# A change to a kernel

A Trainium2 kernel in Tile. Each change is traced through the code before it is run; then its result is given, and at the end why.

## The inputs

From the reference program:

~~~python
D_MODEL = 1024
BATCH = 1
SEQ = 512
DEPTH = 2
N_A = DEPTH // 2
N_B = DEPTH - N_A
POOL_WINDOWS = (2, 4, 8, 16)
N_POOL_GROUPS = len(POOL_WINDOWS)
GROUP_CH = D_MODEL // N_POOL_GROUPS
HEAD_DIM = 64
N_Q_HEADS = D_MODEL // HEAD_DIM
N_KV_HEADS = 4
Q_PER_KV = N_Q_HEADS // N_KV_HEADS
WINDOW = 128
BLOCK = 128
ROPE_THETA = 10000.0
ATTN_SCALE = 1.0 / math.sqrt(HEAD_DIM)
NEG_INF = -1e30
D_FF = 2816
CONV_WIDTH = 3
RMS_EPS = 1e-6
N_MIXERS = 2
N_A_LAYERS = (DEPTH + 1) // 2
N_B_LAYERS = DEPTH // 2
NORM_EPS = 1e-5
D_FF_2 = 4 * D_MODEL
N_MOD = 6
S5_WIDTH = D_MODEL
S5_GROUP = 16
S5_GROUPS = S5_WIDTH // S5_GROUP
S5_STATE = 64
S5_CHUNK = 128
S5_DT_MIN = 0.001
S5_DT_MAX = 0.1
M2_D_INNER = 2 * D_MODEL
M2_HEADDIM = 64
M2_HEADS = M2_D_INNER // M2_HEADDIM
M2_GROUPS = 4
M2_HPG = M2_HEADS // M2_GROUPS
M2_STATE = 128
M2_CONV = 4
M2_CHUNK = 128
M2_CONV_DIM = M2_D_INNER + 2 * M2_GROUPS * M2_STATE
M2_IN_DIM = M2_D_INNER + M2_CONV_DIM + M2_HEADS
M2_DT_MIN = 0.001
def setup_inputs(seed=0):
    out = dict(first_inputs(seed))
    for name, value in second_inputs(seed + 1).items():
        if name != "x":
            out[name + "_2"] = value
    return out
def setup_inputs(seed=0):
    import zlib
    import numpy as np
    out = dict(_drawn_inputs(seed))
    spreads = {}
    factors = {'ffn_conv_b': 3.481,
     'norm_mix_g_2': 5.718,
     'norm_mlp_g_2': 3.869,
     's5_lambda_re_2': 64.0,
     's5_lambda_im_2': 64.0,
     's5_log_dt_2': 64.0,
     's5_b_re_2': 64.0,
     's5_b_im_2': 64.0,
     's5_c_re_2': 64.0,
     's5_c_im_2': 64.0,
     's5_b_glu_2': 8.0,
     'm2_conv_b_2': 43.194,
     'm2_d_2': 52.16,
     'm2_norm_g_2': 25.917}
    for name, (base, spread) in spreads.items():
        noise = np.random.default_rng([zlib.crc32(name.encode()), seed]).standard_normal(out[name].shape)
        drawn = base * np.exp(spread * noise) if base else spread * noise
        out[name] = jnp.asarray(drawn.astype(out[name].dtype))
    for name, factor in factors.items():
        out[name] = (out[name] * factor).astype(out[name].dtype)
    return out
~~~

## The kernel

This version passes the check below. Parts that the changes do not touch are left out, as marked.

~~~python
import math
from contextlib import ExitStack, contextmanager
import numpy as np
import concourse.bass as bass
import concourse.tile as tile
from concourse import mybir
from concourse._compat import with_exitstack
from concourse.masks import make_identity
F32 = mybir.dt.float32
F32R = mybir.dt.float32r
BF16 = mybir.dt.bfloat16
I32 = mybir.dt.int32
# ... lines 13 to 17 left out
P = 128
# ... lines 19 to 21 left out
KD = D // P
# ... lines 23 to 31 left out
FH, MH, SH = 0, 2, 2
# ... lines 33 to 47 left out
def net_kernel(ctx: ExitStack, tc: tile.TileContext, I: dict, out: bass.AP, parts=ALL):
    nc = tc.nc
    V, A, G, T = nc.vector, nc.scalar, nc.gpsimd, nc.tensor
    cst = ctx.enter_context(tc.tile_pool(name="cst", bufs=1))
    xp = ctx.enter_context(tc.tile_pool(name="xp", bufs=1))
    wp = ctx.enter_context(tc.tile_pool(name="wp", bufs=4))
# ... lines 54 to 59 left out
    def nm(s):
        uid[0] += 1
        return f"{s}_{uid[0]}"
    def at(s="a", dt=F32):
# ... lines 64 to 68 left out
    def psmm():
        return psm.tile([P, 512], F32, tag="mm", name=nm("mm"))
# ... lines 71 to 86 left out
    nrow = sum(n for _, n in VECS)
# ... lines 88 to 93 left out
    def load_vecs(tiles):
# ... lines 95 to 110 left out
        def turn():
            for t0, t1, rt in rows:
                pt = psmm()
                T.transpose(pt[:, :t1 - t0], rt[:t1 - t0, :], ident[:t1 - t0, :t1 - t0])
                ins = V.tensor_copy(vec[:, t0:t1], pt[:, :t1 - t0])
            return ins
# ... lines 117 to 125 left out
    def load_x():
        with tc.tile_pool(name="xld", bufs=4) as xld:
# ... lines 128 to 133 left out
            for k in range(KD):
                pt = psmm()
                for t in range(4):
                    T.transpose(pt[:, t * P:(t + 1) * P], xt[t][:, k * P:(k + 1) * P], ident)
                V.tensor_copy(xT[k], pt)
    def wchunk(src, perm=False, gain=None, small=False, later=None):
        _, a, b = src.shape
        n = a * b
        st = wp.tile([P, WC], F32, tag="ws", bufs=3, name=nm("ws"))
# ... lines 143 to 145 left out
            hi = wp.tile([P, WC], F32R, tag="wh", name=nm("wh"))
# ... lines 147 to 170 left out
    def mm3(ps, wh, wl, xh, xl, first, last):
        T.matmul(ps, wh, xh, start=first, stop=False)
        T.matmul(ps, wh, xl, start=False, stop=False)
        return T.matmul(ps, wl, xh, start=False, stop=last).ins
    def mm_chunk(ps, ch, q, xh, xl, nk, span):
        wh, wl, k0, n = ch
        qs, ts = slice(q * P, (q + 1) * P), slice(*span)
        for k in range(n):
            ins = mm3(ps, wh[:, k, qs], wl[:, k, qs], xh[k0 + k][:, ts], xl[k0 + k][:, ts],
                      k0 + k == 0, k0 + k == nk - 1)
        return ins
    def project(W, k0, nk, c0, tiles, xh, xl, evac, **kw):
        for n in range(tiles[0], tiles[1], 2):
            ps = [psmm(), psmm()]
# ... lines 185 to 189 left out
    class Held:
# ... lines 191 to 206 left out
        def run(self, hf, xh, xl, evac):
            for i, (W, k0, nk, c0, apart, kw) in enumerate(self.runs):
                if i not in self.ch:
                    self.load_run(i)
                ps, nq = psmm(), kw.get("ncol", 256) // P
# ... lines 212 to 216 left out
    class Norm:
# ... lines 218 to 235 left out
        def rs(self, span, eps, out=None):
# ... lines 237 to 240 left out
            for j in range(nb):
                for i, acc in enumerate(accs):
                    T.matmul(ps[:, j * P:(j + 1) * P], acc[:, a + j * P:a + (j + 1) * P], ones,
# ... lines 244 to 254 left out
            for j in range(nb):
                T.matmul(p2[:, j * P:(j + 1) * P], ones, dg[:, j * P:(j + 1) * P], start=True, stop=True)
# ... lines 257 to 259 left out
    def split_to(hi, lo, src, span):
        ts = slice(*span)
        hi_ = A.activation(hi[:, ts], src, AF.Copy)
        recent["split"] = hi_.ins
        return hi_, V.tensor_tensor(lo[:, ts], src, f(hi[:, ts]), ALU.subtract)
    class Line:
        def __init__(self):
            self.last = {}
        def __call__(self, ins):
            i = ins.ins
# ... lines 270 to 274 left out
    def staged(stages, lags):
        line = Line()
        for i in range(KD + max(lags)):
            for st, lag in zip(stages, lags):
                if 0 <= i - lag < KD:
                    ins = st(i - lag)
                    if ins is not None:
                        line(ins)
# ... lines 283 to 286 left out
    def warm_sqrt(after):
        with tc.issue_after(after):
            A.activation(cst.tile([P, 1], F32, tag="warm", name=nm("warm")), eps2, AF.Sqrt)
    @contextmanager
    def behind(instructions):
        with ExitStack() as stack:
            for ins in instructions:
                stack.enter_context(tc.issue_after(ins))
            yield
    class PreNorm:
# ... lines 297 to 307 left out
        def run(self, span):
            if self.h is None:
                self.h = [(ht(), ht()) for _ in range(KD)]
            ts = slice(*span)
            rs = self.norm.rs(span, self.eps)
            i, m, _ = self.modulate
# ... lines 314 to 328 left out
    class PreScale(PreNorm):
        late = True
        def __init__(self, norm, eps, gain=None):
            self.norm, self.eps, self.gain = norm, eps, gain
            self.h = [(ht(), ht()) for _ in range(KD)]
# ... lines 334 to 380 left out
    def vecmat(pool, W, ncb, col, done):
        def total(parts, cb):
            ps = psn.tile([P, 512], F32, tag="n", name=nm("pn"))
            for j in range(3):
                for q in range(4):
                    T.matmul(ps[:, 4 * q + j:4 * q + j + 1], parts[j][:, q * P:(q + 1) * P], one16,
# ... lines 387 to 426 left out
    def s5_tables(pool, dr):
        pr, pi = (pool.tile([P, 9, 64], F32, name=nm("s5k")) for _ in range(2))
        cr, ci = (pool.tile([P, 64], F32, name=nm("s5k")) for _ in range(2))
# ... lines 430 to 433 left out
        vr, vi = (at("s5v").rearrange("p (t g) -> p t g", t=8) for _ in range(2))
# ... lines 435 to 437 left out
        buf = [at("s5buf") for _ in range(6)]
        mats = s5_mats(pool, dr, pr, pi, vr, vi, cr, ci, sg, buf[3:])
        next(mats)
        for n in range(8):
            s5_phasors(dr, n, step, sg, buf)
            yield
            for _ in range(3):
# ... lines 445 to 447 left out
    def s5_powers(pool, dr, pr, pi, cr, ci, sg, step):
        def sm(name):
            return pool.tile([P, 64], F32, name=nm(name))
        pp = bgps[0]()
        lam = []
        for src in (I["s5_lambda_re_2"], I["s5_lambda_im_2"]):
# ... lines 454 to 456 left out
            T.transpose(pp[:, :64], t.rearrange("g e p -> g (e p)"), ident[:64, :64])
            o = sm("lamT")
            V.tensor_copy(o, pp[:, :64])
# ... lines 460 to 518 left out
        for _ in range(3):
# ... lines 520 to 529 left out
        ct, si = (b.rearrange("p (g c) -> p g c", g=8) for b in buf[:2])
# ... lines 531 to 547 left out
    def s5_mats(pool, dr, pr, pi, vr, vi, cr, ci, sg, buf):
# ... lines 549 to 571 left out
        for gb in range(8):
# ... lines 573 to 575 left out
            for e in range(2):
                T.transpose(pc[:, e * P:(e + 1) * P], cs[:, e].rearrange("r a p -> r (a p)"), ident)
# ... lines 578 to 614 left out
    def s5_store(pool, dr, gb, hf, cp, vp, b0, dg):
        g4 = slice(8 * gb + 4 * hf, 8 * gb + 4 * hf + 4)
        o4 = slice(4 * hf, 4 * hf + 4)
        c4, vt = tt("c4").rearrange("p (g h t) -> p g h t", g=4, h=16), tt("vt")
# ... lines 619 to 622 left out
        pv, pk = bgps[0](), bgps[0]()
        for g in range(4):
            T.transpose(pv[:, g * P:(g + 1) * P], vp[:, g].rearrange("p s h -> p (s h)"), ident)
            T.matmul(pk[:16, g * P:(g + 1) * P], b0[:, 4 * hf + g, :],
                     cp[:, g, :8, :].rearrange("p t h -> p (t h)"), start=True, stop=True)
        A.activation(vt, pv, AF.Copy)
        nc.scalar.dma_start(tab4(0), vt.rearrange("p (g j) -> p g j", g=4))
# ... lines 630 to 668 left out
    bgps = [psmm]
    def pool_layer(fp):
        ft, sq, dh, dl, ch, xt, xr, band = [], Norm(), [], [], [], [], [], []
        S_ = {}
        ss = fp.tile([P, 8], F32, name="ss")
        rs = fp.tile([P, 4], F32, name="rstm")
        def start():
            A.activation(rs[:, 0:1], eps1, AF.Sqrt)
            src = I["x"].rearrange("b (t p) d -> (b t) p d", p=P)
            for t in range(4):
                a = [at("xld") for _ in range(2)]
# ... lines 680 to 703 left out
        def banded(hf):
# ... lines 705 to 730 left out
            for k in range(KD):
                B = band[k // 2]
                kq = slice((k % 4) * P, (k % 4) * P + P)
                ps = psmm()
                for j in range(2):
                    t = 2 * hf + j
                    o = ps[:, j * P:(j + 1) * P]
                    T.matmul(o, xr[t][k // 4][:, kq], B[:, 2 if t == 0 else 0, :], start=True, stop=t == 0)
                    if t:
                        T.matmul(o, xr[t - 1][k // 4][:, kq], B[:, 1, :], start=False, stop=True)
                    pe = T.transpose(ps[:, 256 + j * P:256 + (j + 1) * P], xt[t][k // 4][:, kq], ident).ins
# ... lines 742 to 745 left out
                last = [A.activation(hi, ps[:, :256], AF.Copy, scale=vc("mix_pre_g", k)).ins,
                        V.scalar_tensor_tensor(lo, ps[:, :256], vc("mix_pre_g", k), f(hi), ALU.mult, ALU.subtract).ins]
# ... lines 748 to 756 left out
        def tail_(hf, nxt):
# ... lines 758 to 760 left out
            for n in range(0, KD, 2):
                ps = psmm()
# ... lines 763 to 783 left out
    def ffn_layer(l, phases, late=None):
        win, wout = I["ffn_w_in"][l], I["ffn_w_out"][l]
        S_ = {"ah": [], "al": [], "ft": [], "sq": Norm()}
# ... lines 787 to 798 left out
        def glu(j, ug, uv):
# ... lines 800 to 805 left out
            S_["split"], _ = split_to(hi, lo, tv, FULL)
# ... lines 807 to 828 left out
        def body_():
            hh, hl = S_["pre"].hi, S_["pre"].lo
            bg[0](3)
            for ph, (j0, j1) in enumerate(phases):
                if ph == len(phases) - 1 and late is not None:
                    late()
                for j in range(j0 if ph else len(hd.runs) // 2 * 2, j1, 2):
                    un = S_["un"]
                    pp = {(i, q): psmm() for i in range(2) if (2 + i, 0) not in un for q in range(2)}
                    src = {i: chunks(win, 0, KD, i * F1 + j * P) for i in range(2) if (i, 0) in pp}
                    if ph == len(phases) - 1 and j == j1 - 2:
                        chs = {i: list(src[i]) for i in src}
                        for q in range(2):
                            for i in src:
                                for ch in chs[i]:
                                    mm_chunk(pp[i, q], ch, q, hh, hl, KD, FULL)
                    else:
                        for _ in range(2):
                            for i in src:
                                ch = next(src[i])
                                for q in range(2):
                                    mm_chunk(pp[i, q], ch, q, hh, hl, KD, FULL)
# ... lines 851 to 853 left out
                    for q in range(2):
                        glu(j + q, *(scaled(pp[i, q]) if (i, q) in pp else un.pop((2 + i, q)) for i in range(2)))
# ... lines 856 to 862 left out
        def tail_(hf, nxt):
            if hf == 0:
                warm_sqrt(S_["split"].ins)
# ... lines 866 to 868 left out
    def rope_tables():
# ... lines 870 to 877 left out
        T.matmul(pf[:, :P], fr, ones[0:1, :], start=True, stop=True)
# ... lines 879 to 893 left out
    def attention_layer(cp, pa, C):
        S_ = {"ft": [], "sq": Norm()}
# ... lines 896 to 920 left out
        def keys_values(hf):
            v = lambda a: a.rearrange("p (j t) -> p j t", j=2)
            half = lambda a: a[:, slice(*HALVES[hf])].unsqueeze(1).broadcast_to([P, 2, 256])
            pk, pv = psmm(), psmm()
            for ps, chs in zip((pk, pv), C["kvw"]):
# ... lines 926 to 936 left out
            V.tensor_tensor(v(vf), v(pv), half(S_["pre"].rs), ALU.mult)
            C["vf", hf] = vf
        def turn_values(hf):
            vf = C["vf", hf]
            for j in range(2):
                pt = psmm()
                for n in range(2):
                    T.transpose(pt[:, n * P:(n + 1) * P], vf[:, 256 * n + j * P:256 * n + (j + 1) * P], ident)
# ... lines 945 to 948 left out
        def q_proj(g):
            ps = [psmm(), psmm()]
# ... lines 951 to 959 left out
        def o_proj(th):
# ... lines 961 to 963 left out
            for n in range(0, KD, 2):
                ps = psmm()
# ... lines 966 to 982 left out
        def body_():
            st = {}
            def scores(g, n):
# ... lines 986 to 988 left out
                for r in range(4):
                    T.matmul(sc[:, r, k0:], C["q", g][r // 2][:, n * P:(n + 1) * P],
# ... lines 991 to 1008 left out
            def turn(g, n):
                s, pts = st[g, n], []
                for hf in range(0 if n else 1, 2):
                    pt = psmm().rearrange("p (r q) -> p r q", r=4)
                    for r in range(4):
                        T.transpose(pt[:, r, :], s[:, r, hf * P:(hf + 1) * P], ident)
# ... lines 1015 to 1021 left out
            def values(g, n):
# ... lines 1023 to 1028 left out
                for i, (hf, pT) in enumerate(pts):
                    T.matmul(po, C["v2"][n - 1 + hf][:, g].rearrange("p e d -> p (e d)"),
                             pT.rearrange("p r q -> p (r q)"), start=i == 0, stop=i == len(pts) - 1)
                pv = po.rearrange("p (j e q) -> p j e q", j=2, e=2)
                hi, lo = (t.rearrange("p (j q) -> p j q", j=2)[:, :, (n % 2) * P:(n % 2 + 1) * P] for t in ob[g, th])
                for e in range(2):
                    rows = slice(64 * e, 64 * e + 64)
                    A.activation(hi[rows], pv[rows, :, e, :], AF.Copy)
                    V.tensor_tensor(lo[rows], pv[rows, :, e, :], f(hi[rows]), ALU.subtract)
            order = [(g, n) for th in range(2) for g in range(4) for n in (2 * th, 2 * th + 1)]
            for _ in q_proj(0):
# ... lines 1040 to 1048 left out
            for i in range(16 + 3):
# ... lines 1050 to 1057 left out
                for _ in range(ATT_F[i]):
                    filler()
                if i in (1, 4):
                    with tc.issue_after(S_["mm"]):
# ... lines 1062 to 1065 left out
        def tail_(hf, nxt):
            if hf:
                for _ in o_proj(1):
# ... lines 1069 to 1073 left out
        S_ = {"ah": [], "al": []}
# ... lines 1075 to 1077 left out
            r = tt("r")
            A.activation(r, ps, AF.Relu)
            squared(r)
        def squared(r):
            G.tensor_tensor(r, r, r, ALU.mult)
            hi, lo = split(r, at)
            S_["ah"].append(hi)
            S_["al"].append(lo)
            bg[0](1)
        def head(hf, pre):
            S_["pre"] = pre
            rs = S_.setdefault("r", {})
            def evac(i, q, ps, span):
                if hf == 0:
                    rs[i, q] = tt("r")
                A.activation(rs[i, q][:, slice(*span)], ps, AF.Relu)
                if hf:
                    squared(rs.pop((i, q)))
            hd.run(hf, pre.hi, pre.lo, evac)
        def down(n, ps, span, nxt=None):
            ts = slice(*span)
            V.scalar_tensor_tensor(xT[n][:, ts], ps, md(i, 5, n), xT[n][:, ts], ALU.mult, ALU.add)
            if nxt is not None:
                nxt.add(xT[n], span, engs(n))
            bg[0](1)
        def body_():
            for q in range(4):
                if q:
                    S_["ah"], S_["al"] = [], []
                project(w1, 0, KD, q * 1024, (0 if q else 2 * MH, 8), S_["pre"].hi, S_["pre"].lo, up)
                if q < 3:
                    project(w2, q * KD, KD, 0, (0, 8), S_["ah"], S_["al"], down)
        def tail_(hf, nxt):
            ev = lambda n, ps, span: down(n, ps, span, nxt)
            if hf == 0:
                project(w2, 3 * KD, KD, 0, (0, 2), S_["ah"], S_["al"], ev)
            tl.run(hf, S_["ah"], S_["al"], lambda i, q, ps, span: ev(2 + 2 * i + q, ps, span))
        return Layer(lambda nxt: PreNorm(nxt, eps2, (i, 3, "norm_mlp_g_2")), hd.load, head, body_, tail_,
                     lambda span, nxt, pre: None)
    def s5_layer(dr, pool, pa):
        S_ = {"gh": [None] * KD, "gl": [None] * KD}
        win, wg = I["s5_w_in_2"][0], I["s5_w_glu_2"][0]
        hd = Held([(win, 0, KD, 256 * n, KD if n == 2 else 0, {"perm": True}) for n in range(SH)])
        g3 = lambda a: a.rearrange("p (g c) -> p g c", g=8)
        U, vt, ct, rot, xs = {}, {}, {}, {}, {}
        def tabs(n):
            if n < KD:
                vt[n] = [at("vt") for _ in range(2)]
                for i in range(2):
                    nc.gpsimd.dma_start(vt[n][i], dr["tab"][n][:, 1024 + 512 * i:1536 + 512 * i])
                rot[n] = [at("rot") for _ in range(2)]
                for i in range(2):
                    nc.sync.dma_start(rot[n][i], dr["tab"][n][:, 512 * i:512 * i + 512])
        def ctabs(n):
            if n < KD:
                ct[n] = pool.tile([P, 2, 8, P], F32, tag="ct", bufs=2, name=nm("ct"))
                nc.sync.dma_start(ct[n].rearrange("p i g j -> p (i g j)"), dr["tab"][n][:, 2048:])
        def u_out(n, ps, span=FULL):
            if span[0] == 0:
                U[n] = tt("usc")
            usc = U[n]
            cs = slice(span[0] // 8, span[1] // 8)
            a = A.activation(usc.rearrange("p (s c) -> p s c", s=8)[:, :, cs], ps.rearrange("p (c s) -> p s c", s=8), AF.Copy)
            S_["lastu"] = [a.ins]
            if span[1] < S:
                return
            nc.scalar.dma_start(dr["u"][n].rearrange("s (h g c) -> (h g) s c", h=16, g=8),
                                usc.rearrange("p (s c) -> p s c", s=8))
            U[n] = at("U")
            nc.sync.dma_start(U[n], dr["u"][n].rearrange("s (h j) -> (s h) j", h=16))
        def swapped(src):
            sw = tt("sw")
            A.activation(sw[:64], src[64:], AF.Copy)
            A.activation(sw[64:], src[:64], AF.Copy)
            return sw
        def states(n):
            cs, sn = rot.pop(n)
            dec = tt("dec")
            G.tensor_copy(g3(dec), dr["r8"][:, 8 * n:8 * n + 8].unsqueeze(2).broadcast_to([P, 8, 64]))
            G.memset(g3(dec)[:, :, 0:1], 0.0)
# ... lines 1158 to 1165 stand in the diff
            V.tensor_tensor(sw, sw, sn, ALU.mult)
            V.tensor_tensor(t1, t1, sw, ALU.subtract)
            st = tt("st")
            V.tensor_tensor_scan(st, dec, t1, 0.0, ALU.mult, ALU.add)
            sw = swapped(st)
            V.tensor_tensor(st, st, cs, ALU.mult)
            V.tensor_tensor(sw, sw, sn, ALU.mult)
            x_ = at("xs")
            G.memset(g3(x_)[:, :, 0:1], 0.0)
            V.tensor_tensor(g3(x_)[:, :, 1:], g3(st)[:, :, :63], g3(sw)[:, :, :63], ALU.add)
            xs[n] = x_
        def outputs(n):
            py = pa.tile([P, 512], F32, tag="py", bufs=1, name=nm("py"))
            for g in range(8):
                w = min(P, 512 - g * 64)
                o = py[:, g * 64:g * 64 + w]
                T.matmul(o, ct[n][:, 1, g], U[n][:, g * 64:g * 64 + w], start=True, stop=False)
                S_["last"] = T.matmul(o, ct[n][:, 0, g], xs[n][:, g * 64:g * 64 + w], start=False, stop=True).ins
            ct.pop(n), U.pop(n), xs.pop(n)
            ys = tt("ys")
            A.activation(ys, py, AF.Copy)
            nc.scalar.dma_start(dr["y"][n].rearrange("g (j c) -> j g c", c=64), g3(ys))
        def gelu(n):
            yf = tt("yf")
            nc.sync.dma_start(yf, dr["y"][n].rearrange("g (h j) -> (g h) j", h=16))
            A.activation(yf, yf, AF.Gelu_apprx_tanh)
            nat = yf.rearrange("p (s c) -> p c s", s=8)
            hi, lo = at("gh", F32R), at("gl", F32R)
            c3 = lambda a: a.rearrange("p (c s) -> p c s", s=8)
            A.activation(c3(hi), nat, AF.Copy)
            V.tensor_tensor(c3(lo), nat, f(c3(hi)), ALU.subtract)
            S_["gh"][n], S_["gl"][n] = hi, lo
        def load():
            hd.load()
            tabs(0)
            ctabs(0)
            tabs(1)
        def head(hf, pre):
            S_["pre"] = pre
            hd.run(hf, pre.hi, pre.lo, lambda i, q, ps, span: u_out(2 * i + q, ps, span))
        def glu_mm(pp, chs, ks):
            for i in range(2):
                for ch in chs[i]:
                    wh, wl, k0, n = ch
                    for q in range(2):
                        for k in range(n):
                            if k0 + k in ks:
                                qs = slice(q * P, (q + 1) * P)
                                mm3(pp[2 * i + q], wh[:, k, qs], wl[:, k, qs], S_["gh"][k0 + k], S_["gl"][k0 + k],
                                    k0 + k == 0, k0 + k == KD - 1)
        def glu(n, pv, pg, span, nxt=None):
            ts = slice(*span)
            sgm = tt("sgm")[:, ts]
            A.activation(sgm, pg, AF.Sigmoid, bias=vc("s5_b_glu_2", KD + n))
            V.scalar_tensor_tensor(sgm, pv, vc("s5_b_glu_2", n), sgm, ALU.add, ALU.mult)
            V.scalar_tensor_tensor(xT[n][:, ts], sgm, md(0, 2, n), xT[n][:, ts], ALU.mult, ALU.add)
            if S_["nxt"] is not None:
                S_["nxt"].add(xT[n], span, engs(n))
        def body_():
# ... lines 1225 to 1240 stand in the diff
                    stack = ExitStack()
                    for ins in S_["lastu"]:
                        stack.enter_context(tc.issue_after(ins))
                if n < KD:
                    states(n)
                    tabs(n + 4)
                    ctabs(n + 1)
                if n == 0:
                    stack.close()
                if 0 <= n - 1 < KD:
                    outputs(n - 1)
                if 0 <= n - 2 < KD:
                    gelu(n - 2)
                if n >= 5:
                    with tc.issue_after(S_["last"]):
                        glu_mm(pp, c0, range(gk, n - 4))
                    gk = n - 4
            S_["gk"] = gk
            S_["pp"], S_["c0"] = pp, c0
        def tail_(hf, nxt):
            S_["nxt"] = nxt
            gh, gl = S_["gh"], S_["gl"]
            if hf == 0:
                glu_mm(S_["pp"], S_["c0"], range(S_["gk"], KD))
                for q in range(2):
                    glu(q, S_["pp"][q], S_["pp"][2 + q], FULL)
                for n in (2, 4):
                    pp = [psmm() for _ in range(4)]
                    cv, cg = chunks(wg, 0, KD, n * P), chunks(wg, 0, KD, D + n * P)
                    for _ in range(2):
                        for i, src in enumerate((cv, cg)):
                            ch = next(src)
                            for q in range(2):
                                mm_chunk(pp[2 * i + q], ch, q, gh, gl, KD, FULL)
                    for q in range(2):
                        glu(n + q, pp[q], pp[2 + q], FULL)
            if hf == 0:
                S_["wg"] = [list(chunks(wg, 0, KD, i * D + 6 * P)) for i in range(2)]
            pp = [psmm(), psmm()]
            for i in range(2):
                for q in range(2):
                    for ch in S_["wg"][i]:
                        mm_chunk(pp[i][:, 256 * q:256 * q + 256], ch, q, gh, gl, KD, HALVES[hf])
            for q in range(2):
                glu(6 + q, pp[0][:, 256 * q:256 * q + 256], pp[1][:, 256 * q:256 * q + 256], HALVES[hf])
        return Layer(lambda nxt: PreNorm(nxt, eps2, (0, 0, "norm_mix_g_2")), load, head, body_, tail_,
                     lambda span, nxt, pre: None)
    def ssd_layer(pool, dpool, pa):
        win, wout = I["m2_w_in_2"][0], I["m2_w_out_2"][0]
        S_ = {"nxt": None}
        dtc, bc0, cc0 = 5152 - P, 2048 + 16 * P, 2048 + 20 * P
        kw8 = {"ncol": P, "kmax": KD}
        hd = Held([(win, 0, KD, c, 0, kw8) for c in (dtc, bc0, cc0)])
        tl = Held([(wout, 12, 4, n * P, 0, {}) for n in range(0, KD, 2)])
        C = {}
        Y = {}
        h8 = lambda a: a.rearrange("p (r d) -> p r d", r=8)
        def pb():
            return pa.tile([P, 512], F32, tag="b", bufs=3, name=nm("pb"))
        def load():
            tri = pool.tile([P, P], F32, name="tri")
            G.memset(tri, 0.25)
            G.affine_select(tri, tri, pattern=[[1, P]], compare_op=ALU.is_ge, fill=0.0, base=0,
                            channel_multiplier=-1)
            dtb = pool.tile([P, 1], F32, name="dtb")
            alog = pool.tile([P, 1], F32, name="alog")
            for c in range(4):
                nc.sync.dma_start(dtb[32 * c:32 * c + 32], I["m2_dt_bias_2"].rearrange("o h -> h o"))
                nc.sync.dma_start(alog[32 * c:32 * c + 32], I["m2_a_log_2"].rearrange("o h -> h o"))
            dv = pool.tile([P, 32], F32, name="dv")
            nc.sync.dma_start(dv, I["m2_d_2"].broadcast_to([P, 32]))
            na = pool.tile([P, 1], F32, name="na")
            exp_exact(alog, lambda d: pool.tile([P, 1], d, tag="sa", bufs=3, name=nm("sa")))
            V.tensor_scalar(na, alog, -1.0, None, ALU.mult)
            C.update(tri=tri, dtb=dtb, dv=dv, na=na)
            hd.load()
        def sm(name):
            return pool.tile([P, P], F32, tag=name, name=nm(name))
        def steps_dt(pd):
            v, e = sm("v"), sm("e")
# ... lines 1321 to 1325 left out
            sc = [tt("sx") for _ in range(3)]
# ... lines 1327 to 1349 left out
            for i, a in enumerate((dt, acs, e)):
                T.transpose(pt[:, i * P:(i + 1) * P], a, ident)
# ... lines 1352 to 1365 left out
        def bc_evac(g, pb_, pc_):
# ... lines 1367 to 1370 left out
            for c in range(4):
                T.transpose(pt[:, c * P:(c + 1) * P], bf[:, c * P:(c + 1) * P], ident)
            A.activation(bt, pt, AF.Copy, scale=0.5)
            Y[g] = dict(bf=bf, cf=cf, bt=bt)
        def proj_bc(g):
            hh, hl = S_["pre"].hi, S_["pre"].lo
            ps = []
            for c0 in (bc0 + g * P, cc0 + g * P):
                ps.append(psmm())
# ... lines 1380 to 1383 left out
        def proj_x(g):
            hh, hl = S_["pre"].hi, S_["pre"].lo
            xs = Y[g]["xs"] = [at("xs") for _ in range(4)]
            for n in (0, 2):
                ps = [psmm(), psmm()]
# ... lines 1389 to 1392 left out
                for q in range(2):
# ... lines 1394 to 1396 left out
                    for c in range(4):
                        T.transpose(pt[:, c * P:(c + 1) * P], t[:, c * P:(c + 1) * P], ident)
# ... lines 1399 to 1404 left out
        def proj_z(g):
            hh, hl = S_["pre"].hi, S_["pre"].lo
            pz = [psmm() for _ in range(4)]
            for wh, wl, k0, n in chunks(win, 0, KD, g * 512, ncol=512, kmax=2):
                for t in range(4):
                    ts = slice(t * P, (t + 1) * P)
                    for k in range(n):
                        kk = k0 + k
                        T.matmul(pz[t], hh[kk][:, ts], wh[:, k], start=kk == 0, stop=False)
                        T.matmul(pz[t], hh[kk][:, ts], wl[:, k], start=False, stop=False)
                        T.matmul(pz[t], hl[kk][:, ts], wh[:, k], start=False, stop=kk == KD - 1)
# ... lines 1416 to 1423 left out
        def wout_steps(g):
            y = Y[g]
            for n in range(0, 8, 2):
                ps = [psmm(), psmm()]
# ... lines 1428 to 1440 left out
        def st1(i):
# ... lines 1442 to 1452 left out
            T.matmul(pc[:, :P], y["bf"][:, cs], y["cf"][:, cs], start=True, stop=True)
# ... lines 1454 to 1466 left out
        def st2(i):
# ... lines 1468 to 1473 left out
            for r in range(8):
                w = min(P, 512 - 64 * r)
                ins = T.matmul(pdg[:, 64 * r:64 * r + w], ab[:, r], xd[:, 64 * r:64 * r + w], start=True, stop=True)
            C["pe"] = {ins.ins.engine: ins.ins.name}
            yy = tt("y")
            state = y.get("state")
            if c:
                po = pb()
                T.matmul(po, y["cf"][:, cs], state, start=True, stop=True)
# ... lines 1483 to 1486 left out
            if c < 3:
                pst = pb()
                T.matmul(pst, y["bt"][:, cs], xe, start=True, stop=True)
# ... lines 1490 to 1525 left out
        def st4(i):
# ... lines 1527 to 1530 left out
            if c == 0:
                y["yh"] = [at("yh", F32R) for _ in range(4)]
                y["yl"] = [at("yl", F32R) for _ in range(4)]
# ... lines 1534 to 1536 left out
            for j in range(4):
                line(T.transpose(pt[:, j * P:(j + 1) * P], yy[:, j * P:(j + 1) * P], ident))
# ... lines 1539 to 1583 left out
    class Background:
        def __init__(self):
            self.gens = []
        def __call__(self, n):
            for g in list(self.gens):
                for _ in range(n):
# ... lines 1590 to 1595 left out
    def finish(last, span, fin, gf):
        dst = out.rearrange("b (t p) d -> (b t) p d", p=P)
        for t in range(span[0] // P, span[1] // P):
# ... lines 1599 to 1601 left out
            for hf in range(2):
                pt = psmm()
                pts.append(pt)
                for k in range(4):
                    T.transpose(pt[:, k * P:(k + 1) * P], xT[4 * hf + k][:, t * P:(t + 1) * P], ident)
# ... lines 1607 to 1661 left out
    def end_tables():
        work.drain()
        close("stk", "psb")
        bgps[0] = psmm
# ... lines 1666 to 1767 left out
~~~

## The check

Each version is built for the chip and then run in the instruction-level simulator with its race detector on. The run must end, and the outputs must be finite and agree with the reference within bounds. A version can fail by a data race, a semaphore race, a deadlock, NaN or inf, wrong values, a read of memory that it has not written, or a refusal by the build. The simulator fills memory that was never written with NaN and refuses most reads of bytes that still belong to an earlier tile. Tile gives a tile its slot at its first write; tiles of one tag take their slots in the order in which the code first writes them, while other ready work may be reordered; a deadlock over slots is found when the kernel is built.

## Change 1, to the kernel above

~~~diff
--- before.py
+++ after.py
@@ -1158,8 +1158,8 @@
             pv = pa.tile([P, 512], F32, tag="pv", bufs=2, name=nm("pv"))
             for g in range(8):
                 w = min(P, 512 - g * 64)
-                T.matmul(pv[:, g * 64:g * 64 + w], vt[n][g // 4][:, (g % 4) * P:(g % 4) * P + P],
-                         U[n][:, g * 64:g * 64 + w], start=True, stop=True)
+                S_["states"] = T.matmul(pv[:, g * 64:g * 64 + w], vt[n][g // 4][:, (g % 4) * P:(g % 4) * P + P],
+                                        U[n][:, g * 64:g * 64 + w], start=True, stop=True).ins
             vt.pop(n)
             sw, t1 = swapped(pv), tt("t1")
             V.tensor_tensor(t1, pv, cs, ALU.mult)
@@ -1225,16 +1225,22 @@
             hh, hl = S_["pre"].hi, S_["pre"].lo
             tabs(2)
             tabs(3)
-            for j in range(2 * SH, KD, 2):
+            def project_u(j):
                 ps = [psmm(), psmm()]
                 for ch in chunks(win, 0, KD, j * P, perm=True):
                     for q in range(2):
                         mm_chunk(ps[q], ch, q, hh, hl, KD, FULL)
                 for q in range(2):
                     u_out(j + q, ps[q])
-            pp = [psmm() for _ in range(4)]
+            for j in range(2 * SH, KD - 2, 2):
+                project_u(j)
+            pp = None
             gk = 0
             for n in range(KD + 2):
+                if n == 3:
+                    with tc.issue_after(S_["states"]):
+                        project_u(KD - 2)
+                    pp = [psmm() for _ in range(4)]
                 if n == 2:
                     c0 = [list(chunks(wg, 0, KD, c)) for c in (0, D)]
                 if n == 0:
~~~

### Trace

1. The diff, hunk by hunk.
- Hunk 1 stores the instruction of each `pv` matmul under `S_["states"]`. Operands, banks and flags do not change. The last one of each call survives.
- Hunk 2a wraps the input projection of `body_` in `project_u(j)`. It touches weight tiles (tags `ws`, `wh`, and whatever low half goes with them), two `mm` PSUM tiles, `usc`, `dr["u"]` and `U[n]`.
- Hunk 2b runs it before the loop only for `range(2 * SH, KD - 2, 2)`.
- Hunk 2c moves the four `pp` tiles to `n == 3`, and puts `project_u(KD - 2)` there under `tc.issue_after(S_["states"])`.

2. Constants. D_MODEL = 1024 and P = 128 give `KD = D // P` = 8, if `D` is D_MODEL. `FH, MH, SH = 0, 2, 2`. The old loop ran j = 4, 6; the new one runs j = 4 only, and j = 6 runs at n = 3. The head still makes U[0] to U[3] through `hd.run` with `2 * i + q`, i = 0, 1. All eight U tiles are therefore still made once each.

3. Is any name read before it exists? `S_["states"]` is set by `states(0)` at n = 0, so at n = 3 it holds the last matmul of `states(2)`. `pp` is None until n = 3, and its first use is `if n >= 5`. `S_["lastu"]` is read at n = 0; it now names the activation of u_out(5) rather than u_out(7). The list has one element either way. `project_u` closes over `hh`, `hl`, set just above. No name is missing.

4. Are U[6] and U[7] read before they are written? `states(6)` comes at n = 6 and `outputs(6)` at n = 7, both after n = 3 in the code. `u_out` with the FULL span writes `usc`, stores it to `dr["u"][n]` and loads `U[n]`, as for 4 and 5. The dependencies follow tile accesses, so this ordering holds.

5. Hunk 1's handle. It is the `.ins` of a TensorE matmul, the same form as `S_["last"]`. The edge puts the PE instructions of `project_u(6)` behind `states(2)`. `states(2)` reads vt[2] and U[2], which do not depend on U[6]. That edge alone closes no cycle.

6. Weight slots. `wp` is opened with `bufs=4`. The line `hi = wp.tile([P, WC], F32R, tag="wh", name=nm("wh"))` gives no `bufs`, so tag `wh` has 4 slots. How many chunks does one call of `chunks(wg, 0, KD, c)` give at 256 columns? In `tail_` the same call shape is consumed by `for _ in range(2): ... ch = next(src)` with `mm_chunk(..., KD, FULL)`. The accumulation stops only at `k0 + k == nk - 1`, so two chunks cover k = 0..7. One full-width call therefore gives two chunks; taking an even split, k = 0..3 and k = 4..7.

7. What is held after n = 2? `c0 = [list(chunks(wg, 0, KD, c)) for c in (0, D)]` makes four chunks in the order A0, A1 (value half), B0, B1 (gate half). All four are drawn out of the generators by `list`. That is exactly the four `wh` slots.

8. Order of first writes in tag `wh`. Before the change: win j = 4 (two), win j = 6 (two), then A0, A1, B0, B1. The win chunks' readers are the `mm_chunk` matmuls that need only `hh`, `hl`, so their slots free without help from c0. After the change: win j = 4 (two), then A0, A1, B0, B1 at n = 2, then N0, N1 for win j = 6 at n = 3. Tiles of one tag are first written in code order, so N0 must come after B1. N0 needs one of c0's slots to be released.

9. When can c0's first slot be released? The readers are in `glu_mm`. By hand:
- n = 5: `range(0, 1)`, k = 0, gk becomes 1.
- n = 6: k = 1.
- n = 7: k = 2.
- n = 8: k = 3.
- n = 9: k = 4.
- `tail_`, hf = 0: `range(S_["gk"], KD)`, k = 5, 6, 7.
So A0 and B0 have their last readers at n = 8, with k = 3; A1 and B1 in the tail.

10. Does the last reader of A0 depend on U[6] or U[7]? By data, k = 3 reads `S_["gh"][3]` from `gelu(3)`, which needs only U[3]. On data alone A0 could be freed, and a slot would come late but come. The suspicion would close there, but for the scheduling edge around the call.

11. The edge: `with tc.issue_after(S_["last"]): glu_mm(pp, c0, range(gk, n - 4))`. `S_["last"]` is set in `outputs`. At n = 8 the condition `if 0 <= n - 1 < KD` holds for 7, so `outputs(7)` runs just before and sets `S_["last"]` to its last matmul. The k = 3 matmuls of n = 8 are therefore ordered behind `outputs(7)` on TensorE. That matmul reads `xs[7]`, and its group's other matmul reads `U[7]`; `xs[7]` comes from `states(7)`, which reads U[7] as well.

12. Following U[7] back: `U[n]` is loaded from `dr["u"][7]`, stored from `usc`, filled from `ps[1]` of `project_u(6)`, whose matmuls read N0 and N1. The chain is then: N0 waits for a release of A0, A1, B0 or B1; the earliest of those (A0 or B0) waits for its k = 3 matmuls; these wait for `outputs(7)`; that waits for U[7]; that waits for N0. The circle is closed and depends on no timing.

13. Would another chunk split save it? With a first chunk shorter than four k, two chunks could not fill four slots differently: the release would move to n = 7 or earlier. At n = 7 the edge is to `outputs(6)`, which needs U[6], also from `project_u(6)`. Only a first chunk of k ≤ 2, released at n = 6 behind `outputs(5)`, would escape; two chunks of unequal size are not suggested by anything printed. The line that sets the split is left out.

14. The rest, briefly. The `mm` PSUM order becomes ps(4), ps(6), then pp; each ps drains through `u_out`, so deferring `pp` adds no hold by itself. The slot counts behind `at` and `tt` are left out; no claim on them. Bank flags on `pp` still start at `k0 + k == 0`, the first matmul of each group.

15. Weighing. Values, names and access order are sound. The certain fault is the weight-slot cycle of step 12: c0 fills all four `wh` slots before the last `win` chunks are asked for, and its release is fenced behind outputs that need those chunks. It would be met at the build, when slots are assigned, before any run. The forecast is a deadlock; the remaining doubt lies in the omitted chunking lines.

Verdict before the run: it deadlocks (chance of passing: 6 in 100).

### Result

The version deadlocked.

~~~text
DeadlockException: Deadlock detected!
Tile wh_2027_11617 (needed by I-11620, InstActivation from kernel.py::161) is waiting for a slot of tag 'wh' of pool 'wp' (bufs=4); all of that tag's slots are held by wh_1996_11525, wh_1999_11531, wh_2002_11537, wh_2005_11543.
Tile ws_2128_12166 (needed by I-12169, InstDMACopy from kernel.py::149) is waiting for a slot of tag 'ws' of pool 'wp' (bufs=3); all of that tag's slots are held by ws_2026_11616, ws_2029_11646, ws_2125_12136.
Tile pv_2071_11817 (needed by I-11818, InstMatmult from kernel.py::1161) is waiting for a slot of tag 'pv' of pool 's5ps' (bufs=2); all of that tag's slots are held by pv_2041_11693, pv_2058_11759.
Tile py_2065_11787 (needed by I-11788, InstMatmult from kernel.py::1182) is waiting for a slot of tag 'py' of pool 's5ps' (bufs=1); all of that tag's slots are held by py_2052_11729.
Tile ct_2064_11785 (needed by I-11786, InstDMACopy from kernel.py::1134) is waiting for a slot of tag 'ct' of pool 's5p' (bufs=2); all of that tag's slots are held by ct_2018_11585, ct_2051_11727.
If the tiles on a line above must be live at the same time, raise bufs= for their tag or give some of them another tag.
  line 1770, in kernel: with tile.TileContext(nc, schedule_with_timeline_sim=True) as tc:
~~~

## Trying a fix

Steps 8 to 12 found this. The message's `wh_2027_11617`, lacking a slot, is the first chunk of the deferred `project_u(KD - 2)`; `wh_1996`, `wh_1999`, `wh_2002` and `wh_2005` are the four `c0` chunks. The repair tried here draws `c0` after that projection.

~~~diff
--- before.py
+++ after.py
@@ -1242,5 +1242,4 @@
                         project_u(KD - 2)
                     pp = [psmm() for _ in range(4)]
-                if n == 2:
                     c0 = [list(chunks(wg, 0, KD, c)) for c in (0, D)]
                 if n == 0:
~~~

Tag `wh` returns to its earlier order: both `win` pairs, then the four `c0` chunks. The last `win` chunks then wait only for readers earlier in the code, while `c0` is still ready before its first use at n = 5. No slot count grows. The `U[6]` and `U[7]` tiles are now written later, among tables and states whose slot counts are left out; a second cycle there is the remaining doubt, and it looks small. Chance of passing: 88 in 100.

The patched version passed the check.

The run confirms that `c0` drawn after the deferred projection clears the deadlock and that no second one shows; the patched version was not run on a chip. It cures the fault for the check and keeps the projection at n = 3. The gate and value chunks lose one iteration of preloading. Drawing `c0` after that projection is one cure at four `wh` slots; more slots are another, untested place to mend.

## Why change 1 failed

The rule, from the settled facts of the check: tiles of one tag take slots in the code's order of first write. Before the change both `win` pairs preceded `c0` in tag `wh`, and by data their readers need, besides the chunks, only `hh` and `hl`. Their slots therefore drained without any reader of `c0`, which could then hold all four.

On a chip. The build stops while the instructions are being ordered, so no program exists and nothing reaches a chip.

The trace in hindsight. Steps 7 to 9, 11 and 12 decided it, on step 6's even split, which rests on left-out lines; that two calls fill all four slots is now settled. Steps 10 and 13 are false on printed lines. The `pp` tiles come from `psmm()`, so they share tag `mm` with the `ps` tiles of the moved projection, which the code writes first. No `glu_mm` matmul, not even k = 0 at n = 5, may therefore make the first write of a `pp` tile before a projection matmul that reads the waiting chunk has written `ps`.

So step 10's late release on data alone would not come, and step 13's first chunk of k ≤ 2 would not escape: the circle closes through tag `mm` whatever the split, as long as `c0` fills all four slots. Step 14 names that order but does not draw this from it. It also left the `at` and `tt` rings open, as those lines are left out; the patched version, which keeps the projection at n = 3, built without a deadlock over them.

To carry over. When a projection is moved later in a software pipeline, list which tiles already hold each slot of its weight tag, and whether their last readers are ordered behind the moved projection: by its results, by a scheduling edge, or by the order of first writes in another tag. Compare its place with the line that preloads other chunks of that tag.
